# A change to a kernel

A Trainium2 kernel in Tile. Each change is traced through the code before it is run; then its result is given, and at the end why.

## The inputs

From the reference program:

~~~python
D_MODEL = 1024
BATCH = 1
SEQ = 512
DEPTH = 2
N_MEM = 256
HEAD_DIM = 64
MAIN_W = 3 * D_MODEL // 4
N_HEADS = MAIN_W // HEAD_DIM
MEM_HEADS = 4
MEM_W = D_MODEL - MAIN_W
MEM_HEAD_DIM = MEM_W // MEM_HEADS
MIX_W = MAIN_W + MEM_W
NSA_KV_HEADS = 1
NSA_KV_W = NSA_KV_HEADS * HEAD_DIM
CMP_LEN = 32
CMP_STRIDE = 16
CMP_HIDDEN = 4 * HEAD_DIM
SLC_BLOCK = 64
SLC_TOPK = 16
WINDOW = 512
NSA_Q_CHUNK = 64
FORCE_SCORE = 1.0e4
MOBA_BLOCK = 256
MOBA_TOPK = 3
MOBA_Q_CHUNK = 8
REL_BUCKETS = 32
REL_MAX_DIST = 128
D_FF = 2816
CONV_W = 3
N_A = DEPTH // 2
N_B = DEPTH - N_A
ALPHA = (2.0 * DEPTH) ** 0.25
BETA = (8.0 * DEPTH) ** -0.25
LN_EPS = 1e-5
NEG_INF = -1e30
TINY = 1e-30
A_IN_SIZES = (MAIN_W, NSA_KV_W, NSA_KV_W, NSA_KV_W, NSA_KV_W, NSA_KV_W, NSA_KV_W, 3 * N_HEADS, MEM_W)
A_IN = sum(A_IN_SIZES)
B_IN_SIZES = (MAIN_W, MEM_W)
B_IN = sum(B_IN_SIZES)
kernel_name = 'yoco_nsa_moba_hybrid'
_drawn_inputs = setup_inputs
def setup_inputs(seed: int = 0) -> dict:
    key = jax.random.key(seed)
    keys = iter(jax.random.split(key, 32))
    def nrm(shape, scale):
        return jax.random.normal(next(keys), shape, jnp.float32) * scale
    L = CMP_LEN * HEAD_DIM
    return {
        'x': nrm((BATCH, SEQ, D_MODEL), 1.0),
        'mem': nrm((BATCH, N_MEM, D_MODEL), 1.0),
        'rel_bias': nrm((REL_BUCKETS, N_HEADS), 0.5),
        'a_w_in': nrm((N_A, D_MODEL, A_IN), D_MODEL ** -0.5),
        'a_cmp_pe_k': nrm((N_A, CMP_LEN, HEAD_DIM), 0.1),
        'a_cmp_w1_k': nrm((N_A, L, CMP_HIDDEN), L ** -0.5),
        'a_cmp_w2_k': nrm((N_A, CMP_HIDDEN, HEAD_DIM), CMP_HIDDEN ** -0.5),
        'a_cmp_pe_v': nrm((N_A, CMP_LEN, HEAD_DIM), 0.1),
        'a_cmp_w1_v': nrm((N_A, L, CMP_HIDDEN), L ** -0.5),
        'a_cmp_w2_v': nrm((N_A, CMP_HIDDEN, HEAD_DIM), CMP_HIDDEN ** -0.5),
        'a_w_mem_kv': nrm((N_A, D_MODEL, 2 * MEM_W), D_MODEL ** -0.5),
        'a_w_out': nrm((N_A, MIX_W, D_MODEL), BETA * MIX_W ** -0.5),
        'shared_w_kv': nrm((D_MODEL, 2 * MAIN_W), D_MODEL ** -0.5),
        'b_w_in': nrm((N_B, D_MODEL, B_IN), D_MODEL ** -0.5),
        'b_w_mem_kv': nrm((N_B, D_MODEL, 2 * MEM_W), D_MODEL ** -0.5),
        'b_w_out': nrm((N_B, MIX_W, D_MODEL), BETA * MIX_W ** -0.5),
        'ln1_g': 1.0 + nrm((DEPTH, D_MODEL), 0.02),
        'ln1_b': nrm((DEPTH, D_MODEL), 0.02),
        'ln2_g': 1.0 + nrm((DEPTH, D_MODEL), 0.02),
        'ln2_b': nrm((DEPTH, D_MODEL), 0.02),
        'ffn_w_in': nrm((DEPTH, D_MODEL, 2 * D_FF), D_MODEL ** -0.5),
        'ffn_conv_w': nrm((DEPTH, CONV_W, D_FF), CONV_W ** -0.5),
        'ffn_conv_b': nrm((DEPTH, D_FF), 0.02),
        'ffn_w_out': nrm((DEPTH, D_FF, D_MODEL), BETA * D_FF ** -0.5),
    }
def setup_inputs(seed=0):
    import zlib
    import numpy as np
    out = dict(_drawn_inputs(seed))
    spreads = {}
    factors = {'a_cmp_pe_k': 8.0,
     'a_cmp_w1_k': 3.391,
     'a_cmp_w2_k': 3.375,
     'a_cmp_pe_v': 5.397,
     'a_w_mem_kv': 2.944,
     'b_w_mem_kv': 2.916,
     'ffn_conv_b': 8.0}
    for name, (base, spread) in spreads.items():
        noise = np.random.default_rng([zlib.crc32(name.encode()), seed]).standard_normal(out[name].shape)
        drawn = base * np.exp(spread * noise) if base else spread * noise
        out[name] = jnp.asarray(drawn.astype(out[name].dtype))
    for name, factor in factors.items():
        out[name] = (out[name] * factor).astype(out[name].dtype)
    return out
~~~

## The kernel

This version passes the check below. Parts that the changes do not touch are left out, as marked.

~~~python
import math
from contextlib import ExitStack
import numpy as np
import concourse.bass as bass
import concourse.tile as tile
from concourse import mybir
from concourse.masks import make_identity
F = mybir.dt.float32
R = mybir.dt.float32r
I32 = mybir.dt.int32
AF = mybir.ActivationFunctionType
ALU = mybir.AluOpType
AX = mybir.AxisListType
D = 1024
S = 512
NT = 4
KC = 8
NH = 12
DH = 64
NMEM = 256
NMH = 4
# ... lines 22 to 28 left out
NREV = 640
NASC = 608
OFF = (0, 128, 384, 768)
def _bucket(n):
    n = np.maximum(n, 0)
    nf = np.maximum(n, 1).astype(np.float32)
    large = 16 + (np.log(nf / np.float32(16)) / np.float32(math.log(128 / 16))
                  * np.float32(16)).astype(np.int32)
    return np.where(n < 16, n, np.minimum(large, 31))
def _onehot():
    dist = np.concatenate([511 - np.arange(NREV), np.arange(NASC) - 127])
    oh = np.zeros((33, NREV + NASC), np.float32)
    row = np.where(dist >= 0, _bucket(dist), 32)
    oh[row, np.arange(NREV + NASC)] = 1.0
    return oh
SBUF = dict(raw=(2, 1024), hi=(4, 1024), lo=(4, 1024), nat=(4, 1024), xh=(1, 4096), xl=(1, 4096),
            o=(1, 4096), v=(2, 2560), pt=(6, 512), p=(4, 1312), kj=(4, 1024), kl=(2, 1024), qq=(5, 512),
            T=(2, 512), pc=(2, 512), ot=(1, 512))
# ... lines 47 to 53 stand in the diff
        self.one = ctx.enter_context(tc.tile_pool(name="one", bufs=1))
        self.st = ctx.enter_context(tc.tile_pool(name="st", bufs=16))
# ... lines 56 to 61 stand in the diff
    def ps(self, tag):
        self.n += 1
        return self.pp[tag].tile([128, 512], F, name=f"ps{tag}_{self.n}", tag=tag)
    def small(self, n, dt=F):
        self.n += 1
        if n <= 4:
            return self.s4.tile([128, 4], dt, name=f"s4_{self.n}", tag="s4")[:, 0:n]
        return self.st.tile([128, 16], dt, name=f"st_{self.n}", tag="st")[:, 0:n]
    def hi(self, dst, src):
        self.nc.scalar.activation(dst, src, AF.Copy)
    def lo(self, dst, src, hi):
        self.nc.vector.tensor_sub(dst, src, hi.bitcast(F))
    def mm(self, o, l, r, start, stop):
        self.nc.tensor.matmul(o, l, r, start=start, stop=stop)
    def mm3(self, o, lh, ll, rh, rl, start, stop):
        self.mm(o, lh, rh, start, False)
        self.mm(o, lh, rl, False, False)
        self.mm(o, ll, rh, False, stop)
    def tr(self, o, i):
        self.nc.tensor.transpose(o, i, self.ident)
    def unit(self, src, k):
        raw, h, l = self.al("raw"), self.al("hi", R), self.al("lo", R)
        v = lambda t: t.rearrange("p (k m) -> p k m", k=k)
        self.nc.sync.dma_start(v(raw), src)
        self.hi(h, raw)
        self.lo_eng.tensor_sub(l, raw, h.bitcast(F))
        return v(h), v(l)
    def cols(self, w, c):
        return self.unit(w[:, c:c + 128].rearrange("(k p) m -> p k m", p=128), 8)
    def rows(self, w, r):
        h, l = self.unit(w[r:r + 128, :].unsqueeze(1), 1)
        return h[:, 0, :], l[:, 0, :]
    def projT(self, ps, w, n0=0, n1=S):
        for k in range(KC):
# ... lines 96 to 101 stand in the diff
            for k in range(4):
                self.tr(ps[:, 128 * k:128 * k + 128], self.nat[tb][:, (4 * half + k) * 128:(4 * half + k) * 128 + 128])
            v = ps.rearrange("p (k t) -> p k t", k=4)
            sl = (slice(None), slice(4 * half, 4 * half + 4), slice(tb * 128, tb * 128 + 128))
            self.hi(self.xh[sl], v)
            self.lo(self.xl[sl], v, self.xh[sl])
    def new_xT(self):
        self.xh = self.al("xh", R).rearrange("p (k t) -> p k t", k=KC)
        self.xl = self.al("xl", R).rearrange("p (k t) -> p k t", k=KC)
    def setup(self):
        nc, a = self.nc, self.a
        self.nat = [self.al("nat") for _ in range(NT)]
        for tb in range(NT):
            nc.sync.dma_start(self.nat[tb], a["x"][0, tb * 128:tb * 128 + 128, :])
        self.ident = self.one.tile([128, 128], F, name="ident")
        make_identity(nc, self.ident)
        self.i2 = self.one.tile([64, 32], F, name="i2")
# ... lines 119 to 125 stand in the diff
    def tables(self):
        nc, a = self.nc, self.a
        oh = self.al("p")
        rb = self.one.tile([33, NH], F, name="rb")
# ... lines 130 to 145 stand in the diff
        ps = self.ps("mm")
        for jj in range(31):
            c = NREV + 16 * (24 - jj) + 96
# ... lines 149 to 159 stand in the diff
        o, e = 64 * half, 64 - 64 * half
        self.nc.scalar.activation(t[o:o + 64, :], ps[o:o + 64, :], AF.Copy, scale=SC)
        self.nc.vector.scalar_tensor_tensor(t[e:e + 64, :], ps[o:o + 64, :], SC, t[o:o + 64, :].bitcast(F),
                                            op0=ALU.mult, op1=ALU.subtract)
        return t
    def k2(self, hi, lo, src, o):
        e = 64 - o
        self.hi(hi[o:o + 64], src)
        self.hi(hi[e:e + 64], src)
        self.lo(lo[o:o + 64], src, hi[o:o + 64])
        self.lo(lo[e:e + 64], src, hi[o:o + 64])
    def k2tile(self, ps, half, tag):
        t = self.al(tag, R)
        hi, lo = t[:, 0:S], t[:, S:2 * S]
        self.k2(hi, lo, ps[64 * half:64 * half + 64, :], 64 * half)
        return hi, lo
    def weights(self, sm, gate, n):
        nc = self.nc
        r = self.small(n)
        nc.vector.tensor_scalar(r, sm, TINY, None, op0=ALU.max)
        nc.vector.reciprocal(r, r)
# ... lines 181 to 229 stand in the diff
        mh = t[:, 0:2048].rearrange("p (k t) -> p k t", k=KC)
        ml = t[:, 2048:4096].rearrange("p (k t) -> p k t", k=KC)
        for b in range(2):
            raw = self.al("raw")
            nc.sync.dma_start(raw, a["mem"][0, b * 128:b * 128 + 128, :])
            for half in range(2):
                ps = self.ps("PT")
                for k in range(4):
                    self.tr(ps[:, 128 * k:128 * k + 128], raw[:, (4 * half + k) * 128:(4 * half + k) * 128 + 128])
                v = ps.rearrange("p (k t) -> p k t", k=4)
                sl = (slice(None), slice(4 * half, 4 * half + 4), slice(b * 128, b * 128 + 128))
                self.hi(mh[sl], v)
                self.lo(ml[sl], v, mh[sl])
        K2 = []
        for pair in range(2):
            wk = self.cols(w, 128 * pair)
            ps = self.ps("mm")
            for k in range(KC):
                self.mm3(ps[:, 0:NMEM], wk[0][:, k, :], wk[1][:, k, :], mh[:, k, :], ml[:, k, :], k == 0, k == KC - 1)
            kt = self.al("kj", R)
            for half in range(2):
                hi, lo = kt[:, 512 * half:512 * half + 256], kt[:, 512 * half + 256:512 * half + 512]
                self.k2(hi, lo, ps[64 * half:64 * half + 64, 0:NMEM], 64 * half)
                K2.append((hi, lo))
        V2 = self.al("kj", R).rearrange("p (b h e) -> p b h e", b=2, h=NMH)
        wv = [self.unit(w[512 * j:512 * j + 512, 256:512].rearrange("(k p) m -> p k m", p=128), 4) for j in range(2)]
        ps = self.ps("mm")
        for b in range(2):
            for k in range(KC):
                sl = slice(128 * b, 128 * b + 128)
                self.mm3(ps[:, 256 * b:256 * b + 256], mh[:, k, sl], ml[:, k, sl],
                         wv[k // 4][0][:, k % 4, :], wv[k // 4][1][:, k % 4, :], k == 0, k == KC - 1)
        pv = ps.rearrange("p (b h e) -> p b h e", b=2, h=NMH)
        for b in range(2):
            self.hi(V2[:, b, :, 0:64], pv[:, b])
            self.lo(V2[:, b, :, 64:128], pv[:, b], V2[:, b, :, 0:64])
        return K2, V2
    def mem_head(self, q2, k2, v2, h):
        nc = self.nc
        P = self.al("p")
        nm, sm = self.small(4), self.small(4)
        for half in range(2):
            ps = self.ps("S")
# ... lines 273 to 277 left out
            for i in (2 * half, 2 * half + 1):
                nc.scalar.activation(P[:, 256 * i:256 * i + 256], ps[:, 256 * (i % 2):256 * (i % 2) + 256], AF.Exp,
                                     bias=nm[:, i:i + 1], scale=-1.0, accum_out=sm[:, i:i + 1])
        r = self.small(4)
        nc.vector.reciprocal(r, sm)
        for i in range(NT):
            L = P[:, 256 * i:256 * i + 256]
            nc.gpsimd.tensor_scalar(L, L, r[:, i:i + 1], 1.0, op0=ALU.mult, op1=ALU.mult)
        O = self.ps("O")
        for c in range(2):
            ps, ph, pl = self.ps("PT"), self.al("pt", R), self.al("pt", R)
# ... lines 289 to 295 left out
    def mem_attention(self, K2, V2, w, c):
        self.o = None
        for pair in range(2):
            ps = self.projT(self.ps("mm"), self.cols(w, c + 128 * pair))
            if self.o is None:
                self.o = self.al("o").rearrange("p (k t) -> p k t", k=KC)
            q = [self.q2(ps, half) for half in range(2)]
            for half in range(2):
                self.mem_head(q[half], K2[2 * pair + half], V2, 2 * pair + half)
    def compress(self, ps, row, pe, w1, w2, is_k):
        nc = self.nc
        t = self.al("p")
        t2, bt, hid, hT = t[:, 0:512], t[:, 512:1024].rearrange("p (c n) -> p c n", c=16), t[0:64, 1024:1280], t[:, 0:64]
# ... lines 309 to 311 left out
        for half in range(2):
# ... lines 313 to 319 left out
        ph = self.ps("PT")
# ... lines 321 to 327 left out
        pt = self.ps("PT")
# ... lines 329 to 331 left out
        po = self.ps("PT")
# ... lines 333 to 337 left out
        else:
# ... lines 339 to 342 left out
            for hh in range(4):
                sl = slice(32 * hh, 32 * hh + 32)
                self.hi(self.vcz[sl, hh, 0:64], po[sl, 0:64])
                self.lo(self.vcz[sl, hh, 64:128], po[sl, 0:64], self.vcz[sl, hh, 0:64])
    def compressed_group(self, g, q2):
        nc = self.nc
        Sb = [self.ps("S").rearrange("p (j n) -> p j n", n=64) for _ in range(2)]
        for qb in range(NT):
            for hh in range(4):
                self.mm(Sb[qb // 2][:, 4 * (qb % 2) + hh, :], q2[hh][:, 128 * qb:128 * qb + 128], self.kc2, True, True)
        L = self.al("p")[:, 0:512].rearrange("p (j n) -> p j n", n=32)
        for qb in range(NT):
            nc.vector.tensor_add(L[:, 4 * qb:4 * qb + 4, :], Sb[qb // 2][:, 4 * (qb % 2):4 * (qb % 2) + 4, 0:32],
                                 self.C[:, 4 * g:4 * g + 4, 24 - 8 * qb:56 - 8 * qb])
        for half in range(2):
            sl = slice(8 * half, 8 * half + 8)
            nc.vector.tensor_add(L[:, sl, :], L[:, sl, :], Sb[half][:, :, 32:64])
        mn, sm = self.small(16), self.small(16)
        nc.vector.tensor_reduce(mn, L, axis=AX.X, op=ALU.min)
        nc.vector.tensor_sub(L, L, mn.unsqueeze(2).to_broadcast([128, 16, 32]))
        nc.scalar.activation(L, L, AF.Exp, scale=-1.0)
        nc.vector.tensor_reduce(sm, L, axis=AX.X, op=ALU.add)
        r = self.small(16)
        nc.vector.tensor_scalar(r, sm, TINY, None, op0=ALU.max)
        nc.vector.reciprocal(r, r)
        nc.vector.tensor_mul(r.rearrange("p (t h) -> p t h", t=NT), r.rearrange("p (t h) -> p t h", t=NT),
                             self.G[:, :, 4 * g:4 * g + 4, 0])
        nc.gpsimd.tensor_mul(L, L, r.unsqueeze(2).to_broadcast([128, 16, 32]))
        ps, ph, pl = self.ps("PT"), self.al("pc", R), self.al("pc", R)
        Lf = L.rearrange("p j n -> p (j n)")
        for qb in range(NT):
            self.tr(ps[:, 128 * qb:128 * qb + 128], Lf[:, 128 * qb:128 * qb + 128])
        self.hi(ph, ps)
        self.lo(pl, ps, ph)
        return ph, pl
    def out_part(self, w, chunks, tb, first, last):
        nc = self.nc
        n = len(chunks)
        t = self.al("kj", R)[:, 0:256 * n].rearrange("p (s k t) -> p s k t", s=2, k=n)
        for k0 in range(0, n, 2):
            c = chunks[k0]
            src = self.o[:, c:c + 2, 128 * tb:128 * tb + 128]
            self.hi(t[:, 0, k0:k0 + 2, :], src)
            self.lo(t[:, 1, k0:k0 + 2, :], src, t[:, 0, k0:k0 + 2, :])
        for half in range(2):
            sl = slice(512 * half, 512 * half + 512)
            ps = self.ps("S" if last and tb % 2 else "mm")
            for k in range(n):
# ... lines 391 to 396 stand in the diff
        self.nc.sync.dma_start(bt, b[l:l + 1, :].to_broadcast([128, D]))
        return gt, bt
    def rstd(self, tb):
        nc = self.nc
        x = self.nat[tb]
        st, mv, y, t = self.small(12), self.small(2), self.small(1), self.small(1)
        for half in range(2):
# ... lines 404 to 406 left out
        nc.vector.tensor_scalar(v, v, EPS, None, op0=ALU.add)
        nc.vector.tensor_scalar(y.bitcast(I32), v.bitcast(I32), 1, None, op0=ALU.logical_shift_right)
        nc.vector.tensor_scalar(y.bitcast(I32), y.bitcast(I32), -1, 0x5F3759DF, op0=ALU.mult, op1=ALU.add)
        for _ in range(3):
            nc.vector.scalar_tensor_tensor(t, y, v, y, op0=ALU.mult, op1=ALU.mult)
            nc.vector.tensor_scalar(t, t, -0.5, 1.5, op0=ALU.mult, op1=ALU.add)
            nc.vector.tensor_mul(y, y, t)
        return mv[:, 0:1], y
    def norm_out(self, tb, gt, bt):
        nc = self.nc
        mu, y = self.rstd(tb)
        for half in range(2):
            c = slice(512 * half, 512 * half + 512)
            x = self.nat[tb][:, c]
# ... lines 421 to 447 stand in the diff
        win, wout = a["ffn_w_in"][l], a["ffn_w_out"][l]
        h = []
        t = self.al("o")
        h += [t[:, 512 * j:512 * j + 512] for j in range(8)]
        for _ in range(2):
            t = self.al("v")
            h += [t[:, 512 * j:512 * j + 512] for j in range(5)]
        h += [self.al("pt") for _ in range(4)]
        def gate(f, pa, pb):
            c = self.al("qq")
            w = self.cw[:, l, :]
            nc.scalar.activation(c, pa, AF.Identity, scale=w[:, 3 * f + 2:3 * f + 3], bias=self.cb[:, l, f:f + 1])
            nc.vector.scalar_tensor_tensor(c[:, 1:S], pa[:, 0:S - 1], w[:, 3 * f + 1:3 * f + 2], c[:, 1:S],
                                           op0=ALU.mult, op1=ALU.add)
            nc.vector.scalar_tensor_tensor(c[:, 2:S], pa[:, 0:S - 2], w[:, 3 * f:3 * f + 1], c[:, 2:S],
                                           op0=ALU.mult, op1=ALU.add)
            nc.scalar.activation(c, c, AF.Gelu_apprx_tanh)
            nc.vector.tensor_mul(h[f], c, pb)
        def wab(f):
            return self.cols(win, 128 * f), self.cols(win, DFF + 128 * f)
        w = [wab(f) for f in range(2)]
        p = [(self.ps("S"), self.ps("mm")) for f in range(2)]
        for half in range(2):
            for f in range(2):
                for j in range(2):
                    self.projT(p[f][j], w[f][j], 256 * half, 256 * half + 256)
        for f in range(2):
            gate(f, *p[f])
        for f in range(2, NF):
            wa, wb = wab(f)
            pa, pb = self.ps("S"), self.ps("mm")
            self.projT(pa, wa)
            self.projT(pb, wb)
            gate(f, pa, pb)
        gt, bt = self.gb(a["ln2_g"], a["ln2_b"], l)
        y = [[self.ps(t) for t in ts] for ts in (("PT", "PT"), ("mm", "mm"), ("S", "S"), ("S", "O"))]
        if not last:
            self.new_xT()
        def prep(f):
            t = self.al("kj", R)
            self.hi(t[:, 0:S], h[f])
            self.lo(t[:, S:2 * S], h[f], t[:, 0:S])
            return t[:, 0:S], t[:, S:2 * S], self.rows(wout, 128 * f)
        def acc(f, tb, hh, hl, w):
            sl = slice(128 * tb, 128 * tb + 128)
            for half in range(2):
                c = slice(512 * half, 512 * half + 512)
                self.mm3(y[tb][half], hh[:, sl], hl[:, sl], w[0][:, c], w[1][:, c], f == 0, f == NF - 1)
        TAIL = 4
        for f in range(NF - TAIL):
            e = prep(f)
            for tb in (1, 0, 2, 3) if f == 0 else range(NT):
                acc(f, tb, *e)
        es = [prep(f) for f in range(NF - TAIL, NF)]
        for tb in range(NT):
            for f in range(NF - TAIL, NF):
                acc(f, tb, *es[f - NF + TAIL])
            for half in range(2):
                c = slice(512 * half, 512 * half + 512)
                nc.vector.scalar_tensor_tensor(self.nat[tb][:, c], self.nat[tb][:, c], ALPHA, y[tb][half],
                                               op0=ALU.mult, op1=ALU.add)
# ... lines 509 to 533 stand in the diff
        V2 = vt[:, 0:1024].rearrange("p (t b e) -> p t b e", t=NT, b=2)
        self.vcz = vt[:, 1024:1536].rearrange("p (h e) -> p h e", h=4)
        self.kc2 = vt[:, 1536:1600]
        self.G = self.one.tile([128, NT, NH, 3], F, name="G")
        raw, sh, sl = self.al("p"), self.al("p", R), self.al("p", R)
        rv, hv, lv = (t.rearrange("p (k m) -> p k m", k=KC) for t in (raw, sh, sl))
        nc.sync.dma_start(rv[:, :, 0:64], w[:, 960:1024].rearrange("(k p) m -> p k m", p=128))
        nc.sync.dma_start(rv[:, :, 64:164], w[:, 1088:1188].rearrange("(k p) m -> p k m", p=128))
        self.hi(sh, raw)
        self.lo(sl, raw, sh)
        for tb in range(NT):
            ps = self.ps("mm")
            t = slice(128 * tb, 128 * tb + 128)
            for k in range(KC):
                self.mm3(ps[:, 0:164], self.xh[:, k, t], self.xl[:, k, t], hv[:, k, :], lv[:, k, :], k == 0, k == KC - 1)
            pv = ps[:, 0:128].rearrange("p (b e) -> p b e", b=2)
            self.hi(V2[:, tb, :, 0:64], pv)
            self.lo(V2[:, tb, :, 64:128], pv, V2[:, tb, :, 0:64])
            nc.scalar.activation(self.G[:, tb].rearrange("p h c -> p (h c)"), ps[:, 128:164], AF.Tanh, scale=0.5)
# ... lines 553 to 558 stand in the diff
        pek, pev = aux[:, 1088:1104], aux[:, 1104:1120]
        for j in range(2):
            nc.sync.dma_start(w2k[:, :, 64 * j:64 * j + 64], a["a_cmp_w2_k"][0].rearrange("(k p) e -> p k e", p=128))
        nc.sync.dma_start(w2v, a["a_cmp_w2_v"][0].rearrange("(k p) e -> p k e", p=128))
        nc.sync.dma_start(pek, a["pe_k"])
# ... lines 564 to 596 stand in the diff
        for j, c in enumerate((c0, c1)):
            self.nc.sync.dma_start(v(raw)[:, :, 64 * j:64 * j + 64], w[:, c:c + 64].rearrange("(k p) m -> p k m", p=128))
        self.hi(h, raw)
        self.lo(l, raw, h)
        return v(h), v(l)
    def layer1(self):
        a = self.a
        self.lo_eng = self.nc.gpsimd
# ... lines 605 to 611 stand in the diff
                ps = self.ps("mm")
                t = slice(128 * tb, 128 * tb + 128)
                for k in range(KC):
# ... lines 615 to 646 stand in the diff
        self.ffn(0, False)
        self.layer1()
        self.ffn(1, True)
def trunk_body(tc, a):
    with ExitStack() as ctx:
        Trunk(tc, ctx, a).run()
_PLAIN = ("x", "mem", "rel_bias", "a_w_in", "a_cmp_w1_k", "a_cmp_w2_k", "a_cmp_w1_v", "a_cmp_w2_v", "a_w_mem_kv",
          "a_w_out", "shared_w_kv", "b_w_in", "b_w_mem_kv", "b_w_out", "ln1_g", "ln1_b", "ln2_g", "ln2_b",
          "ffn_w_in", "ffn_w_out")
def layout(inputs):
    arr = {k: np.ascontiguousarray(inputs[k]) for k in _PLAIN}
    for s in "kv":
        pe = np.asarray(inputs[f"a_cmp_pe_{s}"]).reshape(16, 128)
        arr[f"pe_{s}"] = np.ascontiguousarray(pe.T)
    cw = np.asarray(inputs["ffn_conv_w"]).reshape(2, 3, NF, 128).transpose(3, 0, 2, 1)
# ... lines 662 to 669 stand in the diff
    import concourse.bacc as bacc
    from concourse.bass_utils import run_bass_kernel_spmd
    nc = bacc.Bacc("TRN2", target_bir_lowering=False, num_devices=1)
    arr = layout(inputs)
    aps = {k: nc.dram_tensor(f"in_{k}_dram", v.shape, mybir.dt.from_np(v.dtype), kind="ExternalInput").ap()
           for k, v in arr.items()}
    aps["out"] = nc.dram_tensor("out_0_dram", (1, S, D), F, kind="ExternalOutput").ap()
    with tile.TileContext(nc, schedule_with_timeline_sim=True) as tc:
        trunk_body(tc, aps)
    r = run_bass_kernel_spmd(nc, [{f"in_{k}_dram": v for k, v in arr.items()}], core_ids=[0])
    return r.results[0]["out_0_dram"]
~~~

## The check

Each version is built for the chip and then run in the instruction-level simulator with its race detector on. The run must end, and the outputs must be finite and agree with the reference within bounds. A version can fail by a data race, a semaphore race, a deadlock, NaN or inf, wrong values, a read of memory that it has not written, or a refusal by the build. The simulator fills memory that was never written with NaN and refuses most reads of bytes that still belong to an earlier tile. Tile gives a tile its slot at its first write; tiles of one tag take their slots in the order in which the code first writes them, while other ready work may be reordered; a deadlock over slots is found when the kernel is built.

## Change 1, to the kernel above

~~~diff
--- before.py
+++ after.py
@@ -47,7 +47,7 @@
 PSUM = dict(S=3, PT=2, O=1, mm=2)
 class Trunk:
     def __init__(self, tc, ctx, a):
-        self.nc, self.a, self.n = tc.nc, a, 0
+        self.nc, self.a, self.n, self.queue = tc.nc, a, 0, []
         self.sb = {t: ctx.enter_context(tc.tile_pool(name=f"s_{t}", bufs=b)) for t, (b, _) in SBUF.items()}
         self.pp = {t: ctx.enter_context(tc.tile_pool(name=f"p_{t}", bufs=b, space=bass.MemoryType.PSUM))
                    for t, b in PSUM.items()}
@@ -56,6 +56,19 @@
         self.s4 = ctx.enter_context(tc.tile_pool(name="s4", bufs=24))
         self.lo_eng = self.nc.gpsimd
         self.dr = ctx.enter_context(tc.tile_pool(name="dr", bufs=1, space=bass.MemoryType.DRAM))
+    def later(self, gen):
+        self.queue.append(gen)
+        return gen
+    def fill(self):
+        while self.queue:
+            try:
+                next(self.queue[0])
+                return
+            except StopIteration:
+                self.queue.pop(0)
+    def finish(self, gen):
+        while gen in self.queue:
+            self.fill()
     def al(self, tag, dt=F):
         self.n += 1
         return self.sb[tag].tile([128, SBUF[tag][1]], dt, name=f"{tag}_{self.n}", tag=tag)
@@ -96,6 +109,11 @@
             self.mm3(ps[:, n0:n1], w[0][:, k, :], w[1][:, k, :],
                      self.xh[:, k, n0:n1], self.xl[:, k, n0:n1], k == 0, k == KC - 1)
         return ps
+    def projT_steps(self, ps, w):
+        for k in range(KC):
+            self.mm3(ps, w[0][:, k, :], w[1][:, k, :], self.xh[:, k, :], self.xl[:, k, :], k == 0, k == KC - 1)
+            if k == 3:
+                yield
     def to_xT(self, tb):
         for half in range(2):
             ps = self.ps("PT")
@@ -119,7 +137,6 @@
         nc.vector.tensor_add(self.i2, self.ident[0:64, 0:32], self.ident[0:64, 32:64])
         self.cw = self.one.tile([128, 2, NF * 3], F, name="cw")
         self.cb = self.one.tile([128, 2, NF], F, name="cb")
-        self.lnT = self.one.tile([128, 4, 2, KC], F, name="lnT")
         self.new_xT()
         for tb in range(NT):
             self.to_xT(tb)
@@ -130,16 +147,15 @@
         nc.vector.memset(rb[32:33, :], -BIG)
         nc.sync.dma_start(rb[0:32, :], a["rel_bias"])
         nc.sync.dma_start(oh[0:33, 0:NREV + NASC], a["onehot"])
-        rt = self.al("p")
+        rt = self.one.tile([NH, NREV], F, name="rt")
         for c0, c1 in ((0, 512), (512, NREV)):
             ps = self.ps("mm")
             self.mm(ps[0:NH, 0:c1 - c0], rb, oh[0:33, c0:c1], True, True)
             nc.scalar.activation(rt[0:NH, c0:c1], ps[0:NH, 0:c1 - c0], AF.Copy, scale=-1.0)
         nc.sync.dma_start(self.cw, a["conv_w"])
         nc.sync.dma_start(self.cb, a["conv_b"])
-        nc.sync.dma_start(self.lnT, a["ln_T"])
         self.B = self.dr.tile([NH, 128, NREV], F, name="bias_rows")
-        nc.sync.dma_start(self.B, rt[0:NH, 0:NREV].unsqueeze(1).to_broadcast([NH, 128, NREV]))
+        self.rt = rt
         self.aux = self.al("v")
         self.C = self.aux[:, 0:NH * 56].rearrange("p (h j) -> p h j", h=NH)
         nc.gpsimd.memset(self.C[:, :, 31:56], BIG)
@@ -149,11 +165,13 @@
             self.mm(ps[:, jj * NH:jj * NH + NH], oh[0:33, c:c + 128], rb, True, True)
         nc.scalar.activation(self.C[:, :, 0:31].rearrange("p h j -> p j h"),
                              ps[:, 0:31 * NH].rearrange("p (j h) -> p j h", h=NH), AF.Copy, scale=-1.0)
-    def bias_tile(self, h):
+    def bias_rows(self, h):
+        self.nc.sync.dma_start(self.B[h:h + 1], self.rt[h:h + 1, :].unsqueeze(1).to_broadcast([1, 128, NREV]))
+    def bias_tile(self, h, c0=0):
         t = self.al("T")
-        src = bass.AP(tensor=self.B.tensor, offset=self.B.offset + h * 128 * NREV + 127,
-                      ap=[[NREV - 1, 128], [1, 512]])
-        self.nc.sync.dma_start(t, src)
+        src = bass.AP(tensor=self.B.tensor, offset=self.B.offset + h * 128 * NREV + 127 + c0,
+                      ap=[[NREV - 1, 128], [1, 512 - c0]])
+        self.nc.sync.dma_start(t[:, c0:512], src)
         return t
     def q2(self, ps, half):
         t = self.al("qq", R)
@@ -181,49 +199,51 @@
         if gate is not None:
             nc.vector.tensor_mul(r, r, gate)
         return r
-    def out_head(self, O, h):
+    def out_head(self, O, h, qs=range(NT)):
         t = self.al("ot")
-        self.nc.scalar.activation(t[0:64, :], O[64:128, :], AF.Copy)
+        c = slice(128 * qs[0], 128 * qs[-1] + 128)
+        self.nc.scalar.activation(t[0:64, c], O[64:128, c], AF.Copy)
         o = 64 * (h % 2)
-        self.nc.vector.tensor_add(self.o[o:o + 64, h // 2, :], O[0:64, :], t[0:64, :])
-    def causal(self, q2, k2, T, gate, v, O, start, stop):
-        nc = self.nc
-        A, B, Cb = self.ps("S"), self.ps("S"), self.ps("S")
-        dst = (A[:, 0:128], B[:, 0:256], A[:, 128:512], Cb[:, 0:512])
+        self.nc.vector.tensor_add(self.o[o:o + 64, h // 2, c], O[0:64, c], t[0:64, c])
+    def causal(self, q2, k2, T, gate, v, O, start, stop, qs=range(NT)):
+        nc = self.nc
+        slots = {NT: ((0, 0), (1, 0), (0, 128), (2, 0)), 0: ((0, 0), (0, 128)), 2: ((0, 0), (1, 0))}
+        slots = slots[NT if len(qs) == NT else qs[0]]
+        bank = [self.ps("S") for _ in range(max(b for b, _ in slots) + 1)]
+        dst = {i: bank[b][:, c:c + 128 * (i + 1)] for i, (b, c) in zip(qs, slots)}
         P = self.al("p")
+        L = {i: P[:, OFF[i]:OFF[i] + 128 * (i + 1)] for i in qs}
         nm, sm = self.small(4), self.small(4)
-        for i in range(NT):
-            n = 128 * (i + 1)
+        for i in qs:
             for j in range(2):
-                self.mm(dst[i], q2[:, 128 * i:128 * i + 128], k2[j][:, 0:n], j == 0, j == 1)
-        for i in range(NT):
-            n = 128 * (i + 1)
-            L = P[:, OFF[i]:OFF[i] + n]
-            nc.vector.tensor_tensor_reduce(L, dst[i], T[:, 384 - 128 * i:512], op0=ALU.add, op1=ALU.min,
+                self.mm(dst[i], q2[:, 128 * i:128 * i + 128], k2[j][:, 0:128 * (i + 1)], j == 0, j == 1)
+        for i in qs:
+            nc.vector.tensor_tensor_reduce(L[i], dst[i], T[:, 384 - 128 * i:512], op0=ALU.add, op1=ALU.min,
                                            scale=1.0, scalar=BIG, accum_out=nm[:, i:i + 1])
-        for i in range(NT):
-            L = P[:, OFF[i]:OFF[i] + 128 * (i + 1)]
-            nc.scalar.activation(L, L, AF.Exp, bias=nm[:, i:i + 1], scale=-1.0, accum_out=sm[:, i:i + 1])
-        r = self.weights(sm, gate, 4)
-        for i in range(NT):
-            L = P[:, OFF[i]:OFF[i] + 128 * (i + 1)]
-            nc.gpsimd.tensor_scalar(L, L, r[:, i:i + 1], 1.0, op0=ALU.mult, op1=ALU.mult)
-        banks = (((0, 0),), ((1, 0), (3, 384)), ((2, 0),))
+        self.fill()
+        for i in qs:
+            nc.scalar.activation(L[i], L[i], AF.Exp, bias=nm[:, i:i + 1], scale=-1.0, accum_out=sm[:, i:i + 1])
+        b = slice(qs[0], qs[-1] + 1)
+        r = self.weights(sm[:, b], None if gate is None else gate[:, b], len(qs))
+        for i in qs:
+            nc.gpsimd.tensor_scalar(L[i], L[i], r[:, i - qs[0]:i - qs[0] + 1], 1.0, op0=ALU.mult, op1=ALU.mult)
+        banks = {NT: ((0,), (1, 3), (2,)), 0: ((0, 1),), 2: ((0, 1), (2, 3))}[NT if len(qs) == NT else qs[0]]
         for group in banks:
             ps, ph, pl = self.ps("PT"), self.al("pt", R), self.al("pt", R)
-            end = 0
-            for c, o in group:
-                for i in range(c, NT):
-                    self.tr(ps[:, o + 128 * (i - c):o + 128 * (i - c) + 128],
-                            P[:, OFF[i] + 128 * c:OFF[i] + 128 * c + 128])
-                end = o + 128 * (NT - c)
+            end, cols = 0, []
+            for c in group:
+                own = [i for i in qs if i >= c]
+                for j, i in enumerate(own):
+                    self.tr(ps[:, end + 128 * j:end + 128 * j + 128], L[i][:, 128 * c:128 * c + 128])
+                cols.append((c, 128 * own[0], end, end + 128 * len(own)))
+                end += 128 * len(own)
             self.hi(ph[:, 0:end], ps[:, 0:end])
             self.lo(pl[:, 0:end], ps[:, 0:end], ph[:, 0:end])
-            for c, o in group:
-                n = 128 * (NT - c)
-                last = stop and c == 2
-                self.mm(O[:, 128 * c:S], v(c), ph[:, o:o + n], start and c == 0, False)
-                self.mm(O[:, 128 * c:S], v(c), pl[:, o:o + n], False, last)
+            for c, q0, e0, e1 in cols:
+                o = O[:, q0:128 * qs[-1] + 128]
+                last = stop and group is banks[-1] and c == group[-1]
+                self.mm(o, v(c), ph[:, e0:e1], start and c == 0, False)
+                self.mm(o, v(c), pl[:, e0:e1], False, last)
     def mem_kv(self, w):
         nc, a = self.nc, self.a
         t = self.al("o", R)
@@ -391,6 +411,8 @@
                 self.mm3(ps, t[:, 0, k, :], t[:, 1, k, :], w[k][0][:, sl], w[k][1][:, sl], k == 0, k == n - 1)
             nc.vector.scalar_tensor_tensor(self.nat[tb][:, sl], self.nat[tb][:, sl], ALPHA if first else 1.0, ps,
                                            op0=ALU.mult, op1=ALU.add)
+            if not last and (n > 2 or half):
+                yield
     def gb(self, g, b, l):
         gt, bt = self.al("p")[:, 0:D], self.al("p")[:, 0:D]
         self.nc.sync.dma_start(gt, g[l:l + 1, :].to_broadcast([128, D]))
@@ -421,27 +443,15 @@
             nc.vector.scalar_tensor_tensor(x, x, mu, gt[:, c], op0=ALU.subtract, op1=ALU.mult)
             nc.vector.scalar_tensor_tensor(x, x, y, bt[:, c], op0=ALU.mult, op1=ALU.add)
             nc.sync.dma_start(self.a["out"][0, 128 * tb:128 * tb + 128, c], x)
-    def norm_xT(self, tb, gt, bt, j):
+    def norm_xT(self, tb, gt, bt):
         nc = self.nc
         mu, y = self.rstd(tb)
-        nmr = self.small(1)
-        nc.vector.scalar_tensor_tensor(nmr, mu, -1.0, y, op0=ALU.mult, op1=ALU.mult)
-        z = self.al("p")[:, 0:D]
-        nc.scalar.activation(z, self.nat[tb], AF.Identity, scale=y, bias=nmr)
-        for half in range(2):
-            ps, xt = self.ps("PT"), self.al("qq")
-            for k in range(4):
-                kk = 4 * half + k
-                sl = slice(128 * k, 128 * k + 128)
-                self.tr(ps[:, sl], z[:, 128 * kk:128 * kk + 128])
-                nc.scalar.activation(xt[:, sl], ps[:, sl], AF.Identity, scale=self.lnT[:, j, 0, kk:kk + 1],
-                                     bias=self.lnT[:, j, 1, kk:kk + 1])
-            v = xt.rearrange("p (k t) -> p k t", k=4)
-            sl = (slice(None), slice(4 * half, 4 * half + 4), slice(tb * 128, tb * 128 + 128))
-            self.hi(self.xh[sl], v)
-            self.lo(self.xl[sl], v, self.xh[sl])
-        nc.gpsimd.tensor_mul(self.nat[tb], z, gt)
-        nc.gpsimd.tensor_add(self.nat[tb], self.nat[tb], bt)
+        for half in range(2):
+            c = slice(512 * half, 512 * half + 512)
+            x = self.nat[tb][:, c]
+            nc.vector.scalar_tensor_tensor(x, x, mu, gt[:, c], op0=ALU.subtract, op1=ALU.mult)
+            nc.vector.scalar_tensor_tensor(x, x, y, bt[:, c], op0=ALU.mult, op1=ALU.add)
+        self.to_xT(tb)
     def ffn(self, l, last):
         nc, a = self.nc, self.a
         self.lo_eng = nc.vector
@@ -509,25 +519,28 @@
             if last:
                 self.norm_out(tb, gt, bt)
             else:
-                self.norm_xT(tb, gt, bt, 2 * l + 1)
+                self.norm_xT(tb, gt, bt)
     def mix_part(self, w, chunks, first):
         w = [self.rows(w, 128 * k) for k in chunks]
         for tb in range(NT):
-            self.out_part(w, chunks, tb, first, False)
+            yield from self.out_part(w, chunks, tb, first, False)
     def mix_end(self, w, chunks, l):
         a = self.a
         gt, bt = self.gb(a["ln1_g"], a["ln1_b"], l)
         w = [self.rows(w, 128 * k) for k in chunks]
         self.new_xT()
-        for tb in range(NT):
-            self.out_part(w, chunks, tb, False, True)
-            self.norm_xT(tb, gt, bt, 2 * l)
+        for tb in range(2):
+            yield from self.out_part(w, chunks, tb, False, False)
+            self.norm_xT(tb, gt, bt)
+        self.done = True
+        yield
+        for tb in range(2, NT):
+            for _ in self.out_part(w, chunks, tb, False, True):
+                pass
+            self.norm_xT(tb, gt, bt)
     def layer0(self):
         nc, a = self.nc, self.a
         w = a["a_w_in"][0]
-        K2m, V2m = self.mem_kv(a["a_w_mem_kv"][0])
-        self.tables()
-        self.mem_attention(K2m, V2m, w, 1188)
         ps = self.projT(self.ps("mm"), self.pairs(w, 896, 1024))
         k2 = [self.k2tile(ps, half, "kl") for half in range(2)]
         vt = self.al("v", R)
@@ -553,6 +566,7 @@
         Gf = self.G.rearrange("p t h c -> p (t h c)")
         nc.vector.tensor_scalar(Gf, Gf, 0.5, 0.5, op0=ALU.mult, op1=ALU.add)
         nc.vector.memset(self.G[0:31, 0, :, 0], 0.0)
+        self.tables()
         aux = self.aux
         w2k = aux[:, 700:956].rearrange("p (k e) -> p k e", k=2)
         w2v = aux[:, 960:1088].rearrange("p (k e) -> p k e", k=2)
@@ -564,33 +578,49 @@
         nc.sync.dma_start(pev, a["pe_v"])
         nc.gpsimd.memset(self.vcz.bitcast(F), 0.0)
         ps = self.projT(self.ps("mm"), self.cols(w, 768))
+        K2m, V2m = self.mem_kv(a["a_w_mem_kv"][0])
+        self.mem_attention(K2m, V2m, w, 1188)
         self.compress(ps, 0, pek, a["a_cmp_w1_k"][0], w2k, True)
         self.compress(ps, 64, pev, a["a_cmp_w1_v"][0], w2v, False)
         q = {}
         def project(pair):
-            ps = self.projT(self.ps("mm"), self.cols(w, 128 * pair))
+            ps = self.ps("mm")
+            yield from self.projT_steps(ps, self.cols(w, 128 * pair))
             q[2 * pair], q[2 * pair + 1] = self.q2(ps, 0), self.q2(ps, 1)
-        project(0)
-        project(1)
-        for g in range(3):
-            for hh in range(4):
-                h = 4 * g + hh
-                if h == 5:
-                    self.mix_part(a["a_w_out"][0], (6, 7, 0, 1), True)
-                if h == 9:
-                    self.mix_part(a["a_w_out"][0], (2, 3), False)
-                T = self.bias_tile(h)
-                O = self.ps("O")
-                for br in range(2):
-                    self.causal(q[h], k2[br], T, self.G[:, :, h, 1 + br], lambda c: V2[:, c, br, :], O, br == 0, False)
-                if hh == 0:
-                    pc = self.compressed_group(g, [q[4 * g + j] for j in range(4)])
-                self.mm(O, self.vcz[:, hh, :], pc[0], False, False)
-                self.mm(O, self.vcz[:, hh, :], pc[1], False, True)
-                self.out_head(O, h)
-                if g < 2 and hh in (1, 3):
-                    project(2 * g + 2 + hh // 2)
-        self.mix_end(a["a_w_out"][0], (4, 5), 0)
+            yield
+        def head(h, g, qs, T):
+            O = self.ps("O")
+            for br in range(2):
+                self.causal(q[h], k2[br], T, self.G[:, :, h, 1 + br], lambda c: V2[:, c, br, :], O, br == 0, False, qs)
+            if g not in pc:
+                pc[g] = self.compressed_group(g, [q[4 * g + j] for j in range(4)])
+            c = slice(128 * qs[0], 128 * qs[-1] + 128)
+            self.mm(O[:, c], self.vcz[:, h % 4, :], pc[g][0][:, c], False, False)
+            self.mm(O[:, c], self.vcz[:, h % 4, :], pc[g][1][:, c], False, True)
+            self.out_head(O, h, qs)
+        pc = {}
+        wo = a["a_w_out"][0]
+        for h in range(2):
+            self.bias_rows(h)
+        steps = [self.later(project(p)) for p in range(6)]
+        for h in range(8):
+            if h % 4 == 0:
+                self.finish(steps[h // 2 + 1])
+            if h == 4:
+                self.later(self.mix_part(wo, (6, 7, 0, 1), True))
+            self.bias_rows(h + 2)
+            head(h, h // 4, range(NT), self.bias_tile(h))
+        self.finish(steps[5])
+        self.tail_heads(head, self.later(self.mix_part(wo, (2, 3), False)), wo, 0)
+    def tail_heads(self, head, prior, wo, l):
+        for h in range(8, NH):
+            if l == 0 and h + 2 < NH:
+                self.bias_rows(h + 2)
+            head(h, 2, range(0, 2), self.bias_tile(h, 256))
+        end = self.later(self.mix_end(wo, (4, 5), l))
+        for h in range(8, NH):
+            head(h, 2, range(2, NT), self.bias_tile(h))
+        self.finish(end)
     def pairs(self, w, c0, c1):
         raw, h, l = self.al("raw"), self.al("hi", R), self.al("lo", R)
         v = lambda t: t.rearrange("p (k m) -> p k m", k=KC)
@@ -605,7 +635,7 @@
         w, wkv = a["b_w_in"][0], a["shared_w_kv"]
         K2m, V2m = self.mem_kv(a["b_w_mem_kv"][0])
         def values(g):
-            V = self.al("v", R)[:, 0:2048].rearrange("p (t h e) -> p t h e", t=NT, h=4)
+            VV = V[g] = self.al("v", R)[:, 0:2048].rearrange("p (t h e) -> p t h e", t=NT, h=4)
             wv = [self.unit(wkv[512 * j:512 * j + 512, 768 + 256 * g:1024 + 256 * g].rearrange("(k p) m -> p k m", p=128), 4)
                   for j in range(2)]
             for tb in range(NT):
@@ -615,32 +645,45 @@
                     self.mm3(ps[:, 0:256], self.xh[:, k, t], self.xl[:, k, t],
                              wv[k // 4][0][:, k % 4, :], wv[k // 4][1][:, k % 4, :], k == 0, k == KC - 1)
                 pv = ps[:, 0:256].rearrange("p (h e) -> p h e", h=4)
-                self.hi(V[:, tb, :, 0:64], pv)
-                self.lo(V[:, tb, :, 64:128], pv, V[:, tb, :, 0:64])
-            return V
+                self.hi(VV[:, tb, :, 0:64], pv)
+                self.lo(VV[:, tb, :, 64:128], pv, VV[:, tb, :, 0:64])
+                yield
         q, k2, V = {}, {}, {}
         def project(pair):
-            ps = self.projT(self.ps("mm"), self.cols(wkv, 128 * pair))
+            ps = self.ps("mm")
+            yield from self.projT_steps(ps, self.cols(wkv, 128 * pair))
             k2[2 * pair], k2[2 * pair + 1] = self.k2tile(ps, 0, "kl"), self.k2tile(ps, 1, "kj")
-            ps = self.projT(self.ps("mm"), self.cols(w, 128 * pair))
+            yield
+            ps = self.ps("mm")
+            yield from self.projT_steps(ps, self.cols(w, 128 * pair))
             q[2 * pair], q[2 * pair + 1] = self.q2(ps, 0), self.q2(ps, 1)
-        V[0] = values(0)
+            yield
+        def head(h, g, qs, T):
+            O = self.ps("O")
+            self.causal(q[h], k2[h], T, None, lambda c: V[g][:, c, h % 4, :], O, True, True, qs)
+            self.out_head(O, h, qs)
+        wo = a["b_w_out"][0]
+        for _ in values(0):
+            pass
         self.mem_attention(K2m, V2m, w, 768)
-        project(0)
-        for h in range(NH):
-            if h % 2 == 0 and h < NH - 2:
-                project(h // 2 + 1)
+        steps = {}
+        steps[0] = self.later(project(0))
+        for h in range(8):
+            if h % 2 == 0:
+                self.finish(steps[h // 2])
+                steps[h // 2 + 1] = self.later(project(h // 2 + 1))
             if h in (2, 6):
-                V[h // 4 + 1] = values(h // 4 + 1)
-            if h == 5:
-                self.mix_part(a["b_w_out"][0], (6, 7, 0, 1), True)
-            if h == 9:
-                self.mix_part(a["b_w_out"][0], (2, 3), False)
-            T = self.bias_tile(h)
-            O = self.ps("O")
-            self.causal(q[h], k2[h], T, None, lambda c: V[h // 4][:, c, h % 4, :], O, True, True)
-            self.out_head(O, h)
-        self.mix_end(a["b_w_out"][0], (4, 5), 1)
+                vs = self.later(values(h // 4 + 1))
+            if h == 4:
+                self.finish(vs)
+                self.later(self.mix_part(wo, (6, 7, 0, 1), True))
+            head(h, h // 4, range(NT), self.bias_tile(h))
+            self.fill()
+            self.fill()
+        steps[5] = self.later(project(5))
+        self.finish(vs)
+        self.finish(steps[5])
+        self.tail_heads(head, self.later(self.mix_part(wo, (2, 3), False)), wo, 1)
     def run(self):
         self.setup()
         self.layer0()
@@ -662,8 +705,6 @@
     arr["conv_w"] = np.ascontiguousarray(cw).reshape(128, 2, NF * 3)
     cb = np.asarray(inputs["ffn_conv_b"]).reshape(2, NF, 128).transpose(2, 0, 1)
     arr["conv_b"] = np.ascontiguousarray(cb)
-    ln = np.stack([np.stack([np.asarray(inputs[f"ln{i}_{c}"]) for c in "gb"]) for i in (1, 2)])
-    arr["ln_T"] = np.ascontiguousarray(ln.reshape(2, 2, 2, KC, 128).transpose(4, 2, 0, 1, 3)).reshape(128, 4, 2, KC)
     arr["onehot"] = _onehot()
     return arr
 def kernel(**inputs):
~~~

### Trace

1. The hunks, in order.
- `__init__` gains `self.queue`; `later`, `fill` and `finish` are added: a FIFO of generators, advanced one `yield` per `fill`.
- `projT_steps`: the projection with a `yield` at `k == 3`.
- `lnT` and its load leave; `rt` moves from tag `p` to pool `one` ([12, 640] fp32).
- `bias_rows(h)` writes one head of DRAM `B`; `bias_tile(h, c0)` loads columns c0:512 of tag `T`.
- `out_head` and `causal` take `qs`; the S banks, PT groups and O columns follow it; `self.fill()` sits after the reduce.
- `out_part` becomes a generator; `norm_xT` loses `z`, `qq` and `lnT` and calls `to_xT`.
- `mix_part` and `mix_end` become generators; `mix_end` sets `self.done`.
- `layer0` is reordered, `tail_heads` is new, and layer 1 uses the queue; `ln_T` leaves `layout`.

2. Space. The `SBUF` table is 51328 words, 205312 bytes. Pool `one`, rounded to 32 bytes, is ident 512, i2 128, cw 544, cb 192, rb 64, rt 2560, G 576: 4576. `st` is 16 x 64 = 1024 and `s4` is 24 x 32 = 768. The total is 211680 against about 208 KiB, which the Trainium skill's SBUF page gives as usable. It fits on the printed tiles, with about 1,200 bytes left. Left-out lines could add to this, but none is shown to.

3. `causal` with `qs=range(0,2)`: slots `((0,0),(0,128))` put i=0 in columns 0:128 and i=1 in 128:384 of one S bank. Each two-matmul group finishes before the next `start`. The PSUM page says `first_mm` clears bits and not data, so the finished group survives. The P·V part has group (0,1): c=0 writes O 0:256 with start, c=1 writes 128:256 without. For `range(2,4)` the banks are (0,1),(2,3); `own` is [2,3] for c=0, 1 and 2 and [3] for c=3. O 256:512 is started at c=0. `T` from 256 is enough for i=0 and 1, which read 384:512 and 256:512. These are consistent.

4. `bias_rows`: heads 0 and 1 are written before the loop, then h+2 in each trip, and in the tail heads 10 and 11 while h is 8 and 9. Each head's rows are traced before its `bias_tile`. `rt` is written whole in `tables`, called earlier in `layer0`.

5. Slots of `qq` (5). Do the early projections deadlock? At h=0 `finish(steps[1])` runs project 0 and 1; popping project 1 also runs project 2's first half. Head 0's first fill writes q4 (fifth slot) and q5, which waits for q0. q0 is read by head 0 and `compressed_group(0)`, neither of which needs q5 or tag `mm`, so the scheduler can place them first. Later, q9 waits for q4 (head 4) while projects 4 and 5 hold both `mm` slots; head 4 takes none. The first `mix_part` bank then follows q9. No cycle is found.

6. The line `ps = self.projT(self.ps("mm"), self.cols(w, 768))` holds one `mm` bank over the moved `mem_kv` and `mem_attention`; those use the other one at a time. That closes.

7. `mix_end` first loads `gt, bt` in two of four `p` slots and holds them; second-half heads take one P at a time from the other two. `new_xT` replaces xh and xl after all projections have been traced. Both are in order.

8. Now the generator order against `self.o`. Does a fill run `mix_end` past the rows that heads have written? Layer 0 fills: head 0 consumes project 2 second half and project 3 first half; head 1 project 3 and 4; head 2 project 4 and 5; head 3 project 5's second half, then empties the queue. `mix_part((6,7,0,1))` has n=4, so it yields 8 times, over the 8 fills of heads 4 to 7. In the tail's first loop the first fill pops it and runs `mix_part((2,3))`, four yields; fill 5 empties the queue, and 6 to 8 do nothing.

9. Then `end = self.later(self.mix_end(wo, (4, 5), l))` is alone in the queue. The second loop has 4 heads with two `causal` calls each in layer 0, so 8 fills:
- head 8, br 0: gb, rows, out_part tb 0, columns 0:128; yield after half 1.
- head 8, br 1: norm tb 0, out_part tb 1; yield.
- head 9, br 0: norm tb 1, `self.done = True`, bare `yield`.
- head 9, br 1: resumes at `for tb in range(2, NT)` and runs `out_part` for tb 2 and 3 to the end, with no further yield.

10. Is there a guard that stops at `self.done`? `fill` is `next(self.queue[0])` under `while self.queue`, and `finish` tests only `gen in self.queue`. Neither reads `done`; no printed line does. So the bare `yield` pauses for a single fill only.

11. What the resumed part reads: `src = self.o[:, c:c + 2, 128 * tb:128 * tb + 128]` with c=4, tb=2 is chunks 4 and 5, columns 256:384. Chunk 4 holds heads 8 and 9, chunk 5 heads 10 and 11. Columns 256:512 are written only by `out_head(O, h, qs)` with `qs=range(2, NT)`. At head 9's second fill only head 8 has done so; head 9's `out_head` follows its causal, and heads 10 and 11 have not begun. Partitions 64:128 of chunk 4 and all of chunk 5 in those columns have no write in this tile.

12. Who owned those bytes? Tag `o` has one slot, and `mem_kv` filled it as `t = self.al("o", R)`: words 2048:3072, chunks 4 and 5 of the new tile, are part of `ml`. `mem_attention` writes only chunks 6 and 7 of the new tile. So ACT's `self.hi(...)` in `out_part` reads bytes left by the earlier tile. Tile tracks a read only against writes already traced, so the later `out_head` becomes a write after this read and cannot rescue it.

13. Layer 1 has one fill per head: heads 8, 9 and 10 reach the bare `yield`, and head 11's fill runs tb 2 and 3 before head 11's `out_head`. The same fault, met later.

14. Weighing. Bank layout, space, `qq` and `mm` slots and bias rows hold on the printed lines; a slot cycle at the build remains only a small possibility. The read of `self.o` in layer 0 at head 9's second fill is certain on every schedule, because program order itself puts it before the writes. The simulator refuses most reads of bytes that still belong to an earlier tile, ACT's `self.hi(...)` here among them, so this should stop the run before wrong values or NaN reach an output. The forecast is failure by a read of data this tile never wrote.

Verdict before the run: it reads memory that it has not written, or goes out of bounds (chance of passing: 3 in 100).

### Result

The version read memory that it had not written, or went out of bounds.

~~~text
RuntimeError: Attempt to read data for sbuf tensor o_67_663 (id: 54) accessed memory that's potentially conflicting with
  - o_38_453 (line 74, 
~~~

## Trying a fix

Steps 9 to 12 found it: `o_67_663` is the tile read, and `o_38_453`, likely the `mem_kv` tile, the earlier owner; `line 74` is on its cut side. `mix_end` must stay parked until both layers' second-half heads are traced.

~~~diff
--- before.py
+++ after.py
@@ -533,6 +533,6 @@
             yield from self.out_part(w, chunks, tb, False, False)
             self.norm_xT(tb, gt, bt)
-        self.done = True
-        yield
+        while not self.done:
+            yield
         for tb in range(2, NT):
             for _ in self.out_part(w, chunks, tb, False, True):
@@ -618,7 +618,9 @@
                 self.bias_rows(h + 2)
             head(h, 2, range(0, 2), self.bias_tile(h, 256))
+        self.done = False
         end = self.later(self.mix_end(wo, (4, 5), l))
         for h in range(8, NH):
             head(h, 2, range(2, NT), self.bias_tile(h))
+        self.done = True
         self.finish(end)
     def pairs(self, w, c0, c1):
~~~

Every fill after the norm of tb 1 now parks again, so tb 2 and 3 are traced after head 11's `out_head` in both layers; `finish(end)` sees `done` true and ends. Space is unchanged. `gt` and `bt` hold two of four `p` slots through the remaining heads, which need one P at a time. A slot cycle or a fault hidden later in layer 1 is the remaining risk, and looks small. Chance of passing: 88 in 100.

The patched version passed the check.

The pass bears out the cause and settles the slot-cycle risk; the patched version was not run on a chip. The patch cures the fault: in both layers `out_part` for tb 2 and 3 is traced after the last `out_head`. It gives up only the placing of tb 2 and 3 among the heads, which was the fault; tb 0 and 1 still run in the fills. The order could equally be kept by calling that part from `tail_heads` after the loop.

## Why change 1 failed

The code's own trace order decides this: a queued generator's read belongs where the fill resumes it, and a write traced later cannot supply it. Before the change, `mix_end` was called after the whole head loop, so every `out_head` stood ahead of its reads of `self.o`.

A chip would be harmed: in program order the read precedes the writes, so leftover `ml` values would enter `nat` (not run).

The trace in hindsight. Steps 9 to 12 decided it, and they hold. Step 12's claim that `mem_attention` writes only chunks 6 and 7 rests in part on left-out lines of `mem_head`.

The first run reached the simulator, which settles step 5's slot cycle and step 2's space at the build. It did not reach step 13's layer 1 form. The patched version clears `done` before queuing `mix_end` in each layer and sets it after that layer's loop, so the same wait covers layer 1, and its run passed.

To carry over. When work becomes a generator advanced at fill points, count the fills per trip and check that each resumed read comes after the writes it needs in trace order; a bare `yield` holds it for one fill only, and a flag that nothing reads, such as `self.done`, does not hold it at all.
